# A change to a kernel

A Trainium2 kernel in raw Bass. Each change is traced through the code before it is run; then its result is given, and at the end why.

## The inputs

From the reference program:

~~~python
D_MODEL = 1024
BATCH = 1
SEQ = 512
DEPTH = 1
HGRN_KDIM = 128
HGRN_VDIM = 128
HGRN_HEADS = D_MODEL // HGRN_KDIM
HGRN_WIDTH = HGRN_HEADS * HGRN_KDIM
GLA_CHUNK = 64
SG_CHUNK = 128
SG_GROUP_CH = 128
SG_GROUPS = D_MODEL // SG_GROUP_CH
SG_WIDTH = SG_GROUPS * SG_GROUP_CH
IN_SPLITS = (HGRN_WIDTH, HGRN_WIDTH, HGRN_WIDTH, HGRN_WIDTH, HGRN_WIDTH,
             SG_WIDTH, SG_WIDTH, SG_WIDTH, D_MODEL, D_MODEL)
IN_WIDTH = 5 * HGRN_WIDTH + 3 * SG_WIDTH + 2 * D_MODEL
RMS_EPS = 1e-6
LN_EPS = 1e-5
LB_FLOOR = 1e-20
DEPTH_2 = 2
GRID_W = 64
CTX_LEN = 256
N_MIXERS = 2
BLK = 128
WINDOW = 128
ROPE_BASE = 10000.0
EPS = 1e-6
NEG_INF = -1e30
A_HEADS = 16
A_KV_HEADS = 4
A_GROUP = A_HEADS // A_KV_HEADS
A_HEAD_DIM = 64
A_WIDTH = A_HEADS * A_HEAD_DIM
A_KV_WIDTH = A_KV_HEADS * A_HEAD_DIM
A_IN = A_WIDTH + 2 * A_KV_WIDTH + A_WIDTH
B_HEADS = 16
B_NOPE = 64
B_ROPE = 32
B_V = 64
B_Q_RANK = 256
B_KV_RANK = 128
B_WIDTH = B_HEADS * B_V
_drawn_inputs = setup_inputs
def setup_inputs(seed=0):
    out = dict(first_inputs(seed))
    for name, value in second_inputs(seed + 1).items():
        if name != "x":
            out[name + "_2"] = value
    return out
def setup_inputs(seed=0):
    import zlib
    import numpy as np
    out = dict(_drawn_inputs(seed))
    spreads = {}
    factors = {'gnorm_w': 3.68,
     'ln_w': 5.623,
     'ln_b': 8.0,
     'b_s': 3.073,
     'norm_g_0_2': 8.0,
     'ada_b_0_2': 3.962,
     'a_sinks_0_2': 8.0,
     'norm_g_1_2': 8.0,
     'ada_b_1_2': 5.299,
     'b_q_norm_1_2': 8.0,
     'b_kv_norm_1_2': 8.0}
    for name, (base, spread) in spreads.items():
        noise = np.random.default_rng([zlib.crc32(name.encode()), seed]).standard_normal(out[name].shape)
        drawn = base * np.exp(spread * noise) if base else spread * noise
        out[name] = __import__('jax').numpy.asarray(drawn.astype(out[name].dtype))
    for name, factor in factors.items():
        out[name] = (out[name] * factor).astype(out[name].dtype)
    return out
~~~

## The kernel

This version passes the check below. Parts that the changes do not touch are left out, as marked.

~~~python
import concourse.bass as bass
from concourse import mybir
from contextlib import ExitStack
F32 = mybir.dt.float32
F32R = mybir.dt.float32r
U8 = mybir.dt.uint8
ACT = mybir.ActivationFunctionType
ALU = mybir.AluOpType
AX = mybir.AxisListType
P = 128
D = 1024
KT = D // P
S = 512
NT = S // P
C = 256
# ... lines 16 to 18 left out
STRIP = 256
# ... lines 20 to 38 left out
B_QK = B_NOPE + B_ROPE
ALL = C + S
NC = C // P
BLK = 128
NEG_INF = -1e30
EPS = 1e-6
class Phase:
    def __init__(self, before, iters, strips, counted=True):
# ... lines 47 to 52 left out
        self.t0 = before.t0 + before.iters * before.per if before else 0
        assert len(strips) % 2 == 0 and len(self.split) % 2 == 0
        self.last = before.strips[-2:] if before else ()
# ... lines 56 to 68 left out
def block_kernel(nc, t):
    ctx = ExitStack()
    with ctx:
# ... lines 72 to 83 left out
        w_hi = at("w_hi", [P, 2, 2048], F32R, r_w)
        w_lo = at("w_lo", [P, 2, 2048], F32R, r_w + 16 * KB)
# ... lines 86 to 117 left out
        tmp = at("tmp", [P, 4, S], F32, r_tmp)
# ... lines 119 to 182 left out
        b_hi = at("b_hi", [P, KT, S], F32R, r_h)
        b_lo = at("b_lo", [P, KT, S], F32R, r_vs)
# ... lines 185 to 201 left out
        out_tok = at("out_tok", [P, NT, D], F32, r_yb)
        f_g = at("f_g", [P, KT, S], F32, r_s)
        f_sum = at("f_sum", [P, S], F32, r_tmp + 4 * KB)
        f_inv = at("f_inv", [P, 3, NT], F32, region(64))
        x_again = at("x_again", [P, NT, D], F32, r_s)
        x1T = xT
        ones = at("ones", [P, P], F32, region(512))
# ... lines 209 to 220 left out
        def cols(name):
            a, n = ROW[name]
            return vec[:, a:a + n]
# ... lines 224 to 249 left out
        ps = ctx.enter_context(nc.psum_tensor("ps", [P, 8, S], F32))
# ... lines 251 to 255 left out
        s_proj = sem("s_proj")
# ... lines 257 to 261 left out
        s_free = sem("s_free")
# ... lines 263 to 392 left out
        s_fg = sem("s_fg")
        s_fsq = sem("s_fsq")
        s_fsum = sem("s_fsum")
        s_fstat = sem("s_fstat")
        s_finv = sem("s_finv")
        s_froot = sem("s_froot")
        s_ft = sem("s_ft")
        s_fcp = sem("s_fcp")
        s_fe = [sem("s_fe0"), sem("s_fe1")]
        s_dve = sem("s_dve")
        s_out = sem("s_out")
        block = ctx.enter_context(nc.Block())
        w_in = t["w_in"][0, :, :].rearrange("(k p) n -> p k n", p=P)
        IN = {n: i * D for i, n in enumerate(
# ... lines 407 to 415 left out
        outs = Phase(merge, KT // 4, OUT_STRIPS)
        a_q = Phase(outs, 2, ("q", "q"))
        a_kv = Phase(a_q, 1, ("k", "v"))
        a_g = Phase(a_kv, 2, ("g", "g"))
        a_out = Phase(a_g, 2, ("o", "o"))
        b_in = Phase(a_out, 1, ("cq", "kv"))
        b_g = Phase(b_in, 2, ("g", "g"))
        b_v = Phase(b_g, 1, ("v", "v"), counted=False)
# ... lines 424 to 429 stand in the diff
            return list(range(NC)) + (list(range(max(i - 1, NC), min(i + 2, NC + NT))) if i >= NC else [])
        QUADS = [(g, i) for g in range(A_KV) for i in range(NC + NT)]
        BLOCKS = [[(g, b) for b in quad_blocks(i)] for g, i in QUADS]
        FIRST = [sum(len(b) for b in BLOCKS[:x]) for x in range(A_QUADS + 1)]
        def key_parts(k, i):
            n, lo = P * len(quad_blocks(i)), max(i - 1, NC) * P
            if i < NC or lo == C:
                parts = [(c, k[:, c:min(c + S, n)]) for c in range(0, n, S)]
# ... lines 438 to 441 left out
        def k_of(a, slot, n=STRIP):
            return a[:, slot, 0:KT * n].rearrange("p (k n) -> p k n", k=KT)
        @block.sync
        def _(sp):
            sp.dma_start(ident[:, :], t["ident"]).then_inc(s_const, 16)
            for n in range(NT):
                sp.dma_start(x_tok[:, n, :], t["x"][0, n * P:(n + 1) * P, :]).then_inc(s_x[n], 16)
            sp.dma_start(k_of(raw, 0), w_in[:, :, IN[HEAD_STRIPS[0]]:IN[HEAD_STRIPS[0]] + STRIP]).then_inc(s_raw[0], 32)
            def load(ph, it, s, src):
                n = ph.n(it, s)
                if s >= 2 or ph.last or not (isinstance(it, int) and it == 0):
# ... lines 453 to 455 left out
                    if kinds[0] == "ada":
                        sp.wait_ge(s_ada, ph.a(it, s) - (2 - splits) + 1)
                    else:
                        sp.wait_ge(s_lo, ph.k(it, s) - splits + 1)
                for dst, part in src:
                    sp.dma_start(dst, part).then_inc(s_raw[s % 2], 16 * (2 // len(src)))
            def heads_it(it, s0=0):
                for s, kind in list(enumerate(HEAD_STRIPS))[s0:]:
# ... lines 464 to 468 left out
                    load(heads, it, s, [(k_of(raw, s % 2), src)])
            sp.dma_start(wsT[:, :, :], t["w_s"][0, :, :, :].rearrange("g t s -> t g s")).then_inc(s_ws, 16)
            sp.dma_start(masks_f[:, :, :], t["masks"].rearrange("l p s -> p l s")).then_inc(s_mskf, 16)
            heads_it(0, 1)
            sp.dma_start(bs_all[:, :, :].rearrange("p g t -> p (g t)"), t["b_s"].rearrange("o g t -> o (g t)").partition_broadcast(P)).then_inc(s_lnp, 16)
            for it in range(1, PAIRS):
                heads_it(it)
            for it in range(gates.iters):
                for s in range(2):
                    g = 2 * it + s
                    load(gates, it, s, [(k_of(raw, s)[:, :, h * P:(h + 1) * P],
                                         w_in[:, :, IN[n] + g * P:IN[n] + (g + 1) * P]) for h, n in enumerate(("u", "gb"))])
            def merge_it(it):
                c = it * STRIP
                for s, kind in enumerate(MERGE_STRIPS):
# ... lines 484 to 488 left out
                    if (it, s) in MERGE_LOAD:
                        n = MERGE_LOAD[it, s]
                        if n == 0:
                            sp.wait_ge(s_yal, KT)
                        if n >= 2:
                            sp.wait_ge(s_ada, merge.a0 + 16 * (n - 1))
                        sp.dma_start(k_of(ada_w, n % 2), ada1[:, :, (4 + n) * STRIP:(5 + n) * STRIP]).then_inc(s_aw[n % 2], 16)
            merge_it(0)
            sp.wait_ge(s_yb, GCH)
            sp.wait_ge(s_mix, GCH)
            sp.dma_start(x_again[:, :, :], t["x"][0, :, :].rearrange("(n p) d -> p n d", p=P)).then_inc(s_x2, 16)
            for it in range(1, merge.iters):
                merge_it(it)
            for it in range(outs.iters):
                for s in range(2):
                    load(outs, it, s, [(k_of(raw, s % 2), w_out[:, :, (2 * it + s) * STRIP:(2 * it + s + 1) * STRIP])])
                    if not (it or s):
                        sp.wait_ge(s_proj, merge.t(merge.iters - 1, MERGE_STRIPS.index("pa")) + 2)
                        sp.dma_start(c_tok[:, :, :], t["ctx_2"][0, :, :].rearrange("(n p) d -> p n d", p=P)).then_inc(s_in2, 16)
            sp.wait_ge(s_xt, 2 * KT)
            sp.dma_start(cos_a[:, :], t["cos_a"]).then_inc(s_taba, 16)
            sp.dma_start(sin_a[:, :], t["sin_a"]).then_inc(s_taba, 16)
            sp.dma_start(sink8[:, :], t["a_sinks_0_2"].partition_broadcast(P)).then_inc(s_taba, 16)
            def cols_of(w, c, n=STRIP):
                return w.rearrange("(k p) n -> p k n", p=P)[:, :, c:c + n]
            def plain(ph, w, c0):
                for it in range(ph.iters):
                    for s in range(2):
                        load(ph, it, s, [(k_of(raw, s % 2), cols_of(w, c0 + (2 * it + s) * STRIP))])
# ... lines 518 to 520 left out
            sp.wait_ge(s_free, a_g.t0)
            sp.dma_start(mask_a[:, :], t["mask_a"]).then_inc(s_mska, 16)
            def out_strip(n):
                load(a_out, n // 2, n % 2, [(k_of(raw, n % 2), cols_of(t["a_w_o_0_2"], n * STRIP))])
            out_strip(0)
            for g in range(1, A_KV):
                if g == 2:
                    sp.wait_ge(s_asc, 4 * (NC + NT))
                    out_strip(1)
                    out_strip(2)
                for half in range(2):
                    low, up_ = slice(half * A_HD, (half + 1) * A_HD), slice((1 - half) * A_HD, (2 - half) * A_HD)
                    sp.wait_ge(s_aql, 2 * (g - 1) + half + 1)
                    dst = q_sk[g][:, :, :].rearrange("p (m h) s -> p m h s", h=2)[up_, :, half, :]
                    sp.dma_start(dst.bitcast(F32), q_all[low, 2 * g:2 * g + 2, :]).then_inc(s_aqd, 16)
            sp.wait_ge(s_apv, FIRST[A_QUADS])
            sp.dma_start(cos_b[0:B_QK, :], t["cos_b"]).then_inc(s_tabb, 16)
            sp.dma_start(sin_b[0:B_QK, :], t["sin_b"]).then_inc(s_tabb, 16)
            for n in range(4):
                sp.dma_start(cos_b[B_QK + 8 * n:B_QK + 8 * n + 8, :],
                             t["sin_b"][B_NOPE + 8 * (n ^ 1):B_NOPE + 8 * (n ^ 1) + 8, :]).then_inc(s_tabb, 16)
            out_strip(3)
            load(b_in, 0, 0, [(k_of(raw, 0), cols_of(t["b_w_in_1_2"], 0))])
            load(b_in, 0, 1, [(k_of(raw, 1, B_KVR + B_ROPE), cols_of(t["b_w_in_1_2"], B_QR, B_KVR + B_ROPE))])
            plain(b_g, t["b_w_in_1_2"], B_QR + B_KVR + B_ROPE)
            for s in range(2):
                load(b_v, 0, s, [(raw[:, s, 0:D], t["b_w_ukv_1_2"][:, s * D:(s + 1) * D])])
            uq = t["b_w_uq_1_2"].rearrange("(k p) n -> p k n", p=P)
            for m in range(B_HEADS // 2):
                if m >= 2:
                    sp.wait_ge(s_lo, b_up.k0 + m - 1)
                src = uq[:, :, 2 * m * B_QK:(2 * m + 2) * B_QK].rearrange("p k (h c) -> p k h c", h=2)
                dst = raw[:, m % 2, UP:UP + 4 * P].rearrange("p (k h c) -> p k h c", k=2, h=2)
                for h in range(2):
                    sp.dma_start(dst[:, :, h, 0:B_QK], src[:, :, h, :]).then_inc(s_rup[m % 2], 16)
                    sp.dma_start(dst[:, :, h, B_QK:P], src[:, :, h, B_NOPE:B_QK]).then_inc(s_rup[m % 2], 16)
# ... lines 557 to 566 stand in the diff
                act.wait_ge(s_raw[s % 2], 16 * ph.n(it, s) + 32 - 16 * (s % 2))
                done = ph.t(it, s) - 2
                if used:
                    act.wait_ge(*used)
                elif not (isinstance(done, int) and done <= 0):
                    act.wait_ge(s_proj, done)
                nc.scalar.activation(w_hi[:, ph.w(s), c], raw[:, s % 2, c], ACT.Copy).then_inc(s_hi, 1)
            for name, (a, n) in ROW.items():
# ... lines 575 to 578 left out
            for n, name in enumerate(("ln_w", "ln_b")):
                act.dma_start(ln_rows[n * GCH:(n + 1) * GCH, :], t[name].rearrange("a b -> (a b)").rearrange("(k p) -> k p", p=P)).then_inc(s_const, 16)
            act.wait_ge(s_ones, 1)
            nc.scalar.activation(x0_st[:, 2, :], ones[:, 0:NT], ACT.Sqrt).then_inc(s_warm, 1)
            def hi_half(n):
                c = slice(n * D, (n + 1) * D)
                nc.scalar.activation(w_hi[:, 0, c], raw[:, 0, c], ACT.Copy).then_inc((s_hi0, s_hi)[n], 1)
            for n in range(NT):
                act.wait_ge(s_x[n], 16)
                nc.scalar.activation(xT[:, 2 * n:2 * n + 2, :].rearrange("p a s -> p (a s)"), x_tok[:, n, :], ACT.Square,
# ... lines 589 to 591 left out
            nc.scalar.activation(x0_st[:, 2, :], x0_st[:, 1, :], ACT.Sqrt).then_inc(s_rs, 1)
            act.wait_ge(s_rs, 1)
            for n in range(2, NT):
                nc.scalar.activation(x_tok[:, n, :], x_tok[:, n, :], ACT.Copy, scale=x0_st[:, 2, n:n + 1]).then_inc(s_xsa, 1)
# ... lines 596 to 599 left out
            for k in range(KT):
                act.wait_ge(s_xt, k + 1)
                nc.scalar.activation(h_hi[:, k, :], ps[:, k, :], ACT.Copy, scale=cols("norm_w")[:, k:k + 1]).then_inc(s_hh, 1)
            def set_up():
                act.wait_ge(s_wst, 1)
                nc.scalar.activation(wsT[:, :, :].rearrange("p g s -> p (g s)"), ps[:, 4:6, :].rearrange("p a s -> p (a s)"), ACT.Copy).then_inc(s_wst, 1)
# ... lines 606 to 608 left out
            def ada_part(ph, it, s, bank):
                act.wait_ge(s_ada, ph.a(it, s) + 1)
                nc.scalar.activation(ada_mid(ph, it, s)[:, :], ps[:, bank, 0:STRIP], ACT.Copy).then_inc(s_adasb, 1)
            def ada_out(ph, it, s, bank):
                act.wait_ge(s_adasum, ph.a(it, s) + 1)
                nc.scalar.activation(ada[:, bass.ds(4 * ph.a(it, s), 4)], ps[:, bank, STRIP:STRIP + 4],
                                     ACT.Copy).then_inc(s_adaev, 1)
            def head_tiles(it, first):
                sig = 13 * it
                for s, kind in enumerate(HEAD_STRIPS):
# ... lines 619 to 625 left out
                    for j in range(2):
# ... lines 627 to 629 left out
                        act.wait_ge(s_proj, heads.t(it, s) + j + 1)
                        bank, a, b = ps[:, j, :], tmp[:, 2 * j, :], tmp[:, 2 * j + 1, :]
                        if kind != "i" and not (first and s == 0):
                            act.wait_ge(s_free, heads.t(it, s) + j - 1)
                        if kind == "v":
                            nc.scalar.activation(a, bank, ACT.Square).then_inc(s_sig, 1)
# ... lines 636 to 639 left out
                        elif kind in ("ff", "fb"):
                            nc.scalar.activation(a, bank, ACT.Sigmoid)
                            nc.scalar.activation(b, bank, ACT.Sigmoid, scale=-1.0).then_inc(s_sig, 1)
                        elif kind in ("q", "ga"):
                            nc.scalar.activation(a, bank, ACT.Sigmoid).then_inc(s_sig, 1)
# ... lines 645 to 648 left out
                        if (s, j) in HEAD_ADA:
                            if first and s == 1:
                                act.wait_ge(s_wsum, 1)
                                nc.scalar.activation(ws_sum[:, :, :].rearrange("p g s -> p (g s)"), ps[:, 4:6, :].rearrange("p a s -> p (a s)"),
                                                     ACT.Copy).then_inc(s_wsum, 1)
# ... lines 654 to 668 left out
            def gla_act(g, tt):
                if tt == 0:
                    act.wait_ge(s_ks, g + 1)
                    act.wait_ge(s_y, g + 1)
                    nc.scalar.activation(kb[:, :, :], kb_new[:, :, :], ACT.Copy).then_inc(s_kcopy, 1)
# ... lines 674 to 677 left out
                    nc.scalar.activation(a_diag[:, :, :, :].rearrange("p h n s -> p (h n s)"),
                                         ps[:, 2:4, :].rearrange("p a s -> p (a s)"), ACT.Copy).then_inc(s_gcp_act, 1)
                if tt == 7:
                    act.wait_ge(s_gla, 13 * g + 9)
                    nc.scalar.activation(a_128[:, :, :, :].rearrange("p h n s -> p (h n s)"),
                                         ps[:, 2:4, :].rearrange("p a s -> p (a s)"), ACT.Copy).then_inc(s_gcp_act, 1)
                if tt == 8:
                    act.wait_ge(s_gla, 13 * g + 10)
                    nc.scalar.activation(a_256[:, :, :, :].rearrange("p h n s -> p (h n s)"),
                                         ps[:, 2:6, :].rearrange("p a s -> p (a s)"), ACT.Copy).then_inc(s_gcp_act, 1)
                if tt == 9:
                    act.wait_ge(s_gla, 13 * g + 11)
                    nc.scalar.activation(qf[:, :, :], ps[:, 2:4, :], ACT.Square).then_inc(s_osq, 1)
                if tt == 10:
                    act.wait_ge(s_gms, g + 1)
                    nc.scalar.activation(g_ms[:, 0, :], g_ms[:, 1, :], ACT.Sqrt).then_inc(s_grs, 1)
                    act.wait_ge(s_grs, 2 * g + 1)
                    nc.scalar.activation(qb[:, :, :].rearrange("p h (n c) -> p (h n) c", c=P),
                                         g_ms[:, 0, :].unsqueeze(2).to_broadcast([P, 2 * NT, P]), ACT.Copy).then_inc(s_grs, 1)
# ... lines 697 to 699 left out
            def split_y(g):
                act.wait_ge(s_yb, g + 1)
                nc.scalar.activation(yb_hi[:, g, :], tmp[:, 3, :], ACT.Copy).then_inc(s_ybh, 1)
            g_last = PAIRS - 1
            for g in range(GCH):
                it, s = g // 2, g % 2
                for j in range(2):
# ... lines 707 to 710 left out
                    if tt == 0:
                        act.wait_ge(s_ln, 1)
                        nc.scalar.activation(v_rstd[:, :], v_stat[:, :, 1], ACT.Sqrt).then_inc(s_ln, 1)
                    act.wait_ge(s_proj, gates.t(it, s) + j + 1)
                    if j == 0:
                        act.wait_ge(s_free, gates.t(it, s) - 1)
                        nc.scalar.activation(tmp[:, 0, :], ps[:, 0, :], ACT.Square).then_inc(s_sigg, 1)
# ... lines 718 to 721 left out
                        nc.scalar.activation(tmp[:, 0, :], tmp[:, 1, :], ACT.Sigmoid).then_inc(s_sigg, 1)
                        if g:
                            split_y(g - 1)
                    else:
                        act.wait_ge(s_free, gates.t(it, s))
                        nc.scalar.activation(tmp[:, 2, :], ps[:, 1, :], ACT.Sigmoid).then_inc(s_sigg, 1)
# ... lines 728 to 730 left out
            def merge_act(it):
                for s, kind in enumerate(MERGE_STRIPS):
# ... lines 733 to 739 left out
                    if it == 0 and kind == "ma":
                        act.wait_ge(s_y, PAIRS + 1)
                        for k in range(KT):
                            nc.scalar.activation(ya_hi[:, k, :], y_a[:, k, :], ACT.Copy).then_inc(s_yah, 1)
                    if it == 0 and kind == "mb":
                        act.wait_ge(s_ybl, GCH)
                    for j in range(2):
                        if kind in ("ma", "mb"):
                            act.wait_ge(s_proj, merge.t(it, s) + j + 1)
                            act.wait_ge(s_free, merge.t(it, s) + j - 1)
                            nc.scalar.activation(tmp[:, 2 * x + j, :], ps[:, j, :], ACT.Sigmoid).then_inc(s_sigm, 1)
                        if (it, 2 * s + j) in MERGE_SUM:
                            a = merge.a0 + MERGE_SUM[it, 2 * s + j]
                            act.wait_ge(s_adasum, a + 1)
                            nc.scalar.activation(ada[:, 4 * a:4 * a + 4], ps[:, 7, STRIP:STRIP + 4], ACT.Copy).then_inc(s_adaev, 1)
            for it in range(0, merge.iters):
                merge_act(it)
            def merged_hi(*tiles):
                for k in tiles:
                    act.wait_ge(s_m, k // 2 + 1)
                    nc.scalar.activation(h_hi[:, k, :], merged[:, k, :], ACT.Copy).then_inc(s_mh, 1)
# ... lines 761 to 781 left out
            def mod_hi(i, k, n, high, layer, o):
                shift = ada[:, 48 * layer + 2 * k + o:48 * layer + 2 * k + o + 1]
                src, scale = tmp[:, 2 + i % 2, 0:n], mods[:, o, k:k + 1]
# ... lines 785 to 801 left out
            nc.scalar.activation(c_st[:, 2, :], c_st[:, 1, :], ACT.Sqrt).then_inc(s_croot, 1)
# ... lines 803 to 815 left out
            nc.scalar.activation(x_st[:, 2, :, :], x_st[:, 1, :, :], ACT.Sqrt).then_inc(s_xroot, 1)
# ... lines 817 to 820 left out
            def gate_sig(ph, it, s, j, ctx_):
                act.wait_ge(s_proj, ph.t(it, s) + j + 1)
# ... lines 823 to 828 left out
            def a_stage(g, piece):
                if piece == 0:
                    if g >= 2:
                        act.wait_ge(s_asc, 4 * (NC + NT) * (g - 1))
                    nc.scalar.activation(kh_sk[g][:, :], k_all[:, g, :], ACT.Copy).then_inc(s_akh, 1)
                else:
                    half = piece - 1
                    heads_of = q_sk[g][:, :, :].rearrange("p (m h) s -> p m h s", h=2)
                    r = slice(half * A_HD, (half + 1) * A_HD)
                    nc.scalar.activation(heads_of[r, :, half, :], q_all[r, 2 * g:2 * g + 2, :], ACT.Copy).then_inc(s_aqh, 1)
# ... lines 839 to 865 left out
            def a_even(c):
# ... lines 867 to 869 left out
                nc.scalar.activation(pT[c % 4][:, :], ps[:, 4, :], ACT.Copy).then_inc(s_aph, 1)
            def a_split(g):
                act.wait_ge(s_akl, A_KV)
                act.wait_ge(s_aout, (NC + NT) * (g + 1))
                for k in (2 * g, 2 * g + 1):
                    nc.scalar.activation(a_hi(k), q_all[:, k, :], ACT.Copy).then_inc(s_agh, 1)
# ... lines 876 to 894 left out
            def e_square(k):
                act.wait_ge(s_free, a_out.t0 + k + 1)
# ... lines 897 to 899 left out
                nc.scalar.activation(e_csq[:, k % 2, :] if k else e_csum[:, :], xcT[:, k, :], ACT.Square).then_inc(s_esq, 1)
# ... lines 901 to 913 left out
            nc.scalar.activation(e_st[:, 2, :], e_st[:, 1, :], ACT.Sqrt).then_inc(s_eroot, 1)
            for k in range(KT):
                mod_hi(2 * KT + k, k, S, h_hi[:, k, :], 1, 0)
            for j in range(2):
                act.wait_ge(s_free, b_in.t0 + j + 1)
                nc.scalar.activation(q_sq[:, j, :], cq[:, j, :], ACT.Square).then_inc(s_qsq, 1)
# ... lines 920 to 924 left out
            nc.scalar.activation(q_st[:, 2, :], q_st[:, 1, :], ACT.Sqrt).then_inc(s_qroot, 1)
            act.wait_ge(s_free, b_in.t0 + 3)
            nc.scalar.activation(kv_sq[:, :], ckv[:, :], ACT.Square).then_inc(s_kvsq, 1)
            for j in range(2):
                act.wait_ge(s_mt, 4 * KT + j + 1)
                nc.scalar.activation(cq_hi[:, j, :], ps[:, 6 + j, :], ACT.Copy).then_inc(s_mhi, 1)
            hi(b_g, 0, 1)
            act.wait_ge(s_kvinv, 1)
            nc.scalar.activation(kv_st[:, 2, :], kv_st[:, 1, :], ACT.Sqrt).then_inc(s_kvroot, 1)
            seq = order([b_g])
            for n, (ph, it, s) in enumerate(seq):
# ... lines 936 to 941 left out
                if n == 0:
                    act.wait_ge(s_mt, 4 * KT + 3)
                    nc.scalar.activation(ckv_hi[:, :], ps[:, 6:8, :].rearrange("p a s -> p (a s)")[:, 0:ALL], ACT.Copy).then_inc(s_mhi, 1)
            hi(b_v, 0, 1, (s_proj, b_v.t0), slice(0, UP))
            def up_hi(m):
# ... lines 947 to 949 left out
                c = slice(UP, UP + 6 * P)
                nc.scalar.activation(w_hi[:, m % 2, c], raw[:, m % 2, c], ACT.Copy).then_inc(s_hi, 1)
            def b_exp(x, u):
                act.wait_ge(s_bmax, 4 * x + u + 1)
                n = 4 * x + u
                nc.scalar.activation(prob_b[n % 8][:, :], prob_b[n % 8][:, :], ACT.Exp, bias=m_neg[:, n:n + 1], scale=-1.0,
                                     accum_out=p_sum[:, n:n + 1]).then_inc(s_bexp, 1)
            def b_copy(c):
# ... lines 958 to 960 left out
                nc.scalar.activation(pT_b[c % 4][:, :], ps[:, 4 + c % 2, :], ACT.Copy).then_inc(s_bcp, 1)
            def b_split(j):
                act.wait_ge(s_bout, 2 * j + 2)
                nc.scalar.activation(b_hi[:, j, :], g_lat[:, j, :], ACT.Copy).then_inc(s_boh, 1)
            up_hi(0)
            for nv in range(1, 2 * B_KEYS, 2):
                act.wait_ge(s_vp, nv + 1)
                nc.scalar.activation(vb[:, nv % B_KEYS, nv // B_KEYS * S:(nv // B_KEYS + 1) * S], ps[:, 1, :],
                                     ACT.Copy).then_inc(s_vba, 1)
                if nv == 1:
                    up_hi(1)
            for x in range(B_QUADS + 1):
# ... lines 973 to 984 left out
                if x >= B_QUADS - 3 and x < B_QUADS - 1:
                    n = x - (B_QUADS - 3)
                    hi(b_out, 0, n, (s_up, 6 * (7 + n)))
            b_split(KT - 1)
            nc.scalar.activation(f_inv[:, 0, :], ones[:, 0:NT], ACT.Sqrt)
            for k in range(KT):
                if k in (2, 4):
                    hi(b_out, 1, k // 2 - 1)
                if k == NT + 1:
# ... lines 994 to 1010 stand in the diff
                pool.wait_ge(s_hi, ph.k(it, s) + 1)
                for a in range(c.start, c.stop, S):
                    p = slice(a, min(a + S, c.stop))
                    last = nc.gpsimd.tensor_tensor(w_lo[:, ph.w(s), p], raw[:, s % 2, p], w_hi[:, ph.w(s), p].bitcast(F32),
                                                   ALU.subtract)
                last.then_inc(s_lo, 1)
            nc.gpsimd.memset(cT[:, :], 0.0).then_inc(s_czero, 1)
            nc.gpsimd.memset(ones[:, :], 1.0).then_inc(s_ones, 1)
            for n in range(2):
                c = slice(n * D, (n + 1) * D)
                pool.wait_ge((s_hi0, s_hi)[n], 1)
                nc.gpsimd.tensor_tensor(w_lo[:, 0, c], raw[:, 0, c], w_hi[:, 0, c].bitcast(F32),
# ... lines 1023 to 1030 left out
            def split_y(g):
                pool.wait_ge(s_ybh, g + 1)
                nc.gpsimd.tensor_tensor(yb_lo[:, g, :], tmp[:, 3, :], yb_hi[:, g, :].bitcast(F32), ALU.subtract).then_inc(s_ybl, 1)
# ... lines 1034 to 1041 left out
            def ya_low(*tiles):
                for k in tiles:
                    pool.wait_ge(s_yah, k + 1)
                    nc.gpsimd.tensor_tensor(ya_lo[:, k, :], y_a[:, k, :], ya_hi[:, k, :].bitcast(F32), ALU.subtract).then_inc(s_yal, 1)
            for it in range(0, merge.iters):
                for x, s in enumerate(merge.split[1:]):
# ... lines 1048 to 1071 left out
            def q_low(g, half):
                heads_of = q_sk[g][:, :, :].rearrange("p (m h) s -> p m h s", h=2)
                r = slice(half * A_HD, (half + 1) * A_HD)
                pool.wait_ge(s_aqh, 2 * g + half + 1)
                pool.wait_ge(s_asum, (NC + NT) * (g - 1) + half + 3)
# ... lines 1077 to 1134 left out
            def b_split(j):
                pool.wait_ge(s_boh, j + 1)
                nc.gpsimd.tensor_tensor(b_lo[:, j, :], g_lat[:, j, :], b_hi[:, j, :].bitcast(F32), ALU.subtract).then_inc(s_bol, 1)
# ... lines 1138 to 1152 left out
        def _(dve):
            v = nc.vector
            chain = {"n": 0}
            def link(ins):
                chain["n"] = chain["n"] + 1
                ins.then_inc(s_dve, 1)
                dve.wait_ge(s_dve, chain["n"])
# ... lines 1160 to 1162 left out
            v.reciprocal(x0_st[:, 1, :], x0_st[:, 1, :]).then_inc(s_ms, 1)
# ... lines 1164 to 1174 left out
            def set_up():
# ... lines 1176 to 1190 left out
                v.tensor_reduce(pick2[:, :], pairs, AX.X, ALU.add).then_inc(s_setup, 1)
# ... lines 1192 to 1225 left out
            def gla_keep(g, l):
                bank = 2 + 2 * (l % 2)
# ... lines 1228 to 1242 left out
            def head_tiles(it, first):
                g = it - 1
                sig = 12 * it
                for x, s in enumerate(heads.split):
                    kind = HEAD_STRIPS[s]
                    for j in range(2):
# ... lines 1249 to 1263 left out
                        bank, a, b = ps[:, j, :], tmp[:, 2 * j, :], tmp[:, 2 * j + 1, :]
# ... lines 1265 to 1491 left out
            st = ps[:, 2, 4 * NT:6 * NT].rearrange("p (n a) -> p n a", a=2)
# ... lines 1493 to 1575 left out
            def a_inverse(x):
                u = 4 * x
                dve.wait_ge(s_asums, x + 1)
                v.reciprocal(r_inv[:, u:u + 4], r_inv[:, u:u + 4]).then_inc(s_ainv, 1)
            def a_done(x):
# ... lines 1581 to 1584 left out
                bank = ps[:, 6 + x % 2, :].rearrange("p (a m q) -> p a m q", a=2, m=2)
# ... lines 1586 to 1589 left out
            dve.wait_ge(s_free, a_out.t0)
# ... lines 1591 to 1615 left out
            for k in range(KT):
                j = k % 2
                dve.wait_ge(s_proj, a_out.t0 + k + 1)
# ... lines 1619 to 1623 left out
            ada_b = modulation(1, "norm_g_1_2")
            dve.wait_ge(s_estat, 1)
            st = ps[:, 5, 2 * (NT + NC):3 * (NT + NC)]
            link(v.tensor_reduce(st, ps[:, 5, 0:2 * (NT + NC)].rearrange("p (a c) -> p c a", a=2), AX.X, ALU.add))
            link(v.tensor_scalar(st, st, 1.0 / D, EPS, ALU.mult, ALU.add))
            v.reciprocal(e_st[:, 1, :], st).then_inc(s_einv, 1)
            dve.wait_ge(s_espread, 1)
            modulate(2 * KT, range(KT), x1T, S, ada_b, 0, ps[:, 4, :], h_lo, h_hi)
            for j in range(2):
                dve.wait_ge(s_proj, b_in.t0 + j + 1)
# ... lines 1634 to 1636 left out
            st = ps[:, 4, 2 * NT:3 * NT]
            link(v.tensor_reduce(st, ps[:, 4, 0:2 * NT].rearrange("p (a c) -> p c a", a=2), AX.X, ALU.add))
            link(v.tensor_scalar(st, st, 1.0 / B_QR, EPS, ALU.mult, ALU.add))
            v.reciprocal(q_st[:, 1, :], st).then_inc(s_qinv, 1)
            dve.wait_ge(s_proj, b_in.t0 + 3)
            v.tensor_copy(ckv[:, C:ALL], ps[:, 2, :])
            v.tensor_copy(ckv[:, 0:C], ps[:, 0, 0:C]).then_inc(s_free, 1)
            dve.wait_ge(s_proj, b_in.t0 + 4)
# ... lines 1645 to 1653 left out
            st = ps[:, 5, NT + NC:2 * (NT + NC)]
            link(v.tensor_scalar(st, ps[:, 5, 0:NT + NC], 1.0 / B_KVR, EPS, ALU.mult, ALU.add))
            v.reciprocal(kv_st[:, 1, :], st).then_inc(s_kvinv, 1)
# ... lines 1657 to 1688 left out
            dve.wait_ge(s_free, b_v.t0)
            both = slice(B_NOPE, P)
# ... lines 1691 to 1709 left out
            def b_max(x, u):
# ... lines 1711 to 1715 left out
                v.tensor_tensor_reduce(out=prob_b[n % 8][:, :], in0=src, in1=no_mask[:, 0:1].to_broadcast([P, ALL]),
                                       scale=-float(B_QK) ** -0.5, scalar=-NEG_INF, op0=ALU.add, op1=ALU.min,
                                       accum_out=m_neg[:, n:n + 1]).then_inc(s_bmax, 1)
            def b_inverse(x):
                dve.wait_ge(s_bexp, 4 * x + 4)
                v.reciprocal(r_inv[:, 4 * x:4 * x + 4], p_sum[:, 4 * x:4 * x + 4]).then_inc(s_binv, 1)
# ... lines 1722 to 1728 left out
            for x in range(B_QUADS + 2):
                for u in range(4):
                    if x < B_QUADS:
                        b_max(x, u)
                    if u == 1 and x >= 2:
                        b_done(x - 2)
                    if u == 1 and 1 <= x <= B_QUADS:
                        b_inverse(x - 1)
# ... lines 1737 to 1761 stand in the diff
            pe.wait_ge(s_const, N_CONST)
            nc.tensor.transpose(ps[:, 7, P:P + 2 * GCH], ln_rows[0:2 * GCH, :], ident[0:2 * GCH, 0:2 * GCH])
            nc.tensor.transpose(ps[:, 7, 0:VROWS], vec_rows[0:VROWS, :], ident[0:VROWS, 0:VROWS]).then_inc(s_vt, 1)
            for a in range(2):
                pe.wait_ge(s_xsd, a + 1)
                pe.wait_ge(s_xsa, a + 1)
                for k in range(KT):
                    if a == 0 and k == KT - 1:
# ... lines 1770 to 1779 left out
            def first_tile():
                pe.wait_ge(s_ones, 1)
                pe.wait_ge(s_lo0, 1)
                wh, wl = k_of(w_hi, 0), k_of(w_lo, 0)
                for k in range(KT):
# ... lines 1785 to 1787 left out
                    mm(ps[:, 0, :], wh[:, k, 0:P], h_hi[:, k, :], start=(k == 0), stop=False)
                    mm(ps[:, 0, :], wh[:, k, 0:P], h_lo[:, k, :], start=False, stop=False)
                    last = mm(ps[:, 0, :], wl[:, k, 0:P], h_hi[:, k, :], start=False, stop=(k == KT - 1))
                last.then_inc(s_proj, 1)
            def weight_sums():
                pe.wait_ge(s_wst, 2)
                for a in range(2):
                    last = mm(ps[:, 4 + a, :], ones[:, :], wsT[:, 4 * a:4 * a + 4, :].rearrange("p g s -> p (g s)"), start=True, stop=True)
                last.then_inc(s_wsum, 1)
            def project(ph, it, s, j, tok, xh=h_hi, xl=h_lo, ready=None):
                pe.wait_ge(s_lo, ph.k(it, s) + 1)
                t0 = ph.t(it, s) + j
                if not (isinstance(t0, int) and t0 < 2):
                    pe.wait_ge(s_free, t0 - 1)
                wh, wl = k_of(w_hi, ph.w(s)), k_of(w_lo, ph.w(s))
                if tok:
                    for n in range(2):
                        tk = slice((2 * j + n) * P, (2 * j + n + 1) * P)
                        out = ps[:, j, n * STRIP:(n + 1) * STRIP]
                        for k in range(KT):
                            mm(out, h_hi[:, k, tk], wh[:, k, :], start=(k == 0), stop=False)
                            mm(out, h_hi[:, k, tk], wl[:, k, :], start=False, stop=False)
                            last = mm(out, h_lo[:, k, tk], wh[:, k, :], start=False, stop=(k == KT - 1))
# ... lines 1811 to 1818 left out
                last.then_inc(s_proj, 1)
# ... lines 1820 to 2003 left out
            def project2(ph, it, s, j, lat, ctx_, c, kt=KT, k_n=STRIP, ready=None):
                pe.wait_ge(s_lo, ph.k(it, s) + 1)
                pe.wait_ge(s_free, ph.t(it, s) + j - 1)
                wh, wl = k_of(w_hi, s % 2, k_n), k_of(w_lo, s % 2, k_n)
# ... lines 2008 to 2021 left out
            def weigh3(out, ph, s, c, x, k, kt=KT, k_n=STRIP):
                wh, wl = k_of(w_hi, s % 2, k_n), k_of(w_lo, s % 2, k_n)
# ... lines 2024 to 2027 left out
            def half(j, n=P):
# ... lines 2029 to 2059 left out
            for j in range(2):
                pe.wait_ge(s_lo, a_kv.k(0, 1) + 1)
                pe.wait_ge(s_free, a_kv.t(0, 1) + j - 1)
                wh, wl = k_of(w_hi, 1), k_of(w_lo, 1)
# ... lines 2064 to 2134 left out
            for it in range(2):
                for s in range(2):
                    for j in range(2):
                        pe.wait_ge(s_lo, a_out.k(it, s) + 1)
                        pe.wait_ge(s_free, a_out.t(it, s) + j - 1)
                        wh, wl, c = k_of(w_hi, s), k_of(w_lo, s), slice(j * P, (j + 1) * P)
# ... lines 2141 to 2148 left out
                        last.then_inc(s_proj, 1)
            pe.wait_ge(s_free, b_in.t0)
# ... lines 2151 to 2164 left out
            for k in range(KT):
                pe.wait_ge(s_mlo, 2 * KT + k + 1)
                for j in range(2):
                    last = weigh3(ps[:, j, :], b_in, 0, half(j), H, k)
                    if k == KT - 1:
                        last.then_inc(s_proj, 1)
# ... lines 2171 to 2180 left out
            for j in range(2):
                pe.wait_ge(s_free, b_in.t0 + j + 1)
                for k in range(KT):
                    last = weigh3(ps[:, j, 0:C], b_in, 1, half(j, B_ROPE), HC, k, k_n=B_KVR + B_ROPE)
                last.then_inc(s_proj, 1)
# ... lines 2186 to 2224 left out
            for nv in range(2 * B_KEYS):
# ... lines 2226 to 2230 left out
                else:
                    pe.wait_ge(s_free, b_v.t0)
# ... lines 2233 to 2236 left out
                mm(out, ckv_lo[:, tk], v_cols(w_hi, s), start=False, stop=True).then_inc(s_vp, 1)
# ... lines 2238 to 2262 left out
            def b_weigh(x, b):
# ... lines 2264 to 2267 left out
                for half in range(2):
                    h = 2 * (x // 2) + half
                    last = mm(ps[half * B_V:(half + 1) * B_V, 6, 0:C], vb[:, b, h * B_V:(h + 1) * B_V],
                              pT_b[c % 4][:, half * C:(half + 1) * C], start=(b == 0), stop=(b == B_KEYS - 1))
# ... lines 2272 to 2280 left out
            for x in range(B_QUADS + 1):
# ... lines 2282 to 2290 left out
                    if x and b:
                        b_weigh(x - 1, b - 2)
                        b_weigh(x - 1, b - 1)
                if x < B_QUADS - 1:
                    b_scores(x + 1, 0)
                    b_scores(x + 1, 1)
                if x:
                    b_weigh(x - 1, B_KEYS - 2)
# ... lines 2299 to 2327 stand in the diff
    i = np.arange(P)
    masks = np.zeros((7, P, P), np.float32)
    for l in range(7):
        b = 2 ** l
        masks[l] = (i[:, None] // (2 * b) == i[None, :] // (2 * b)) & (i[:, None] // b != i[None, :] // b)
    row, col = np.arange(S) // 64, np.arange(S) % 64
    def rotary(dim, heads, ahead=0):
        nf = dim // 4
        inv = np.float32(10000.0) ** (-np.arange(nf, dtype=np.float32) / np.float32(nf))
# ... lines 2337 to 2339 left out
        cos = np.concatenate([np.ones((ahead, S), np.float32), np.cos(ang).T])
# ... lines 2341 to 2349 left out
OUT_SHAPE = (1, S, D)
# ... lines 2351 to 2365 left out
~~~

## The check

Each version is built for the chip and then run in the instruction-level simulator with its race detector on. The run must end, and the outputs must be finite and agree with the reference within bounds. A version can fail by a data race, a semaphore race, a deadlock, NaN or inf, wrong values, a read of memory that it has not written, or a refusal by the build. The simulator fills memory that was never written with NaN and refuses most reads of bytes that still belong to an earlier tile.

## Change 1, to the kernel above

~~~diff
--- before.py
+++ after.py
@@ -424,6 +424,7 @@
         b_up = Phase(b_v, B_HEADS // 4, ("up", "up"), counted=False)
         b_out = Phase(b_up, 2, ("o", "o"))
         b_out.n0 -= B_HEADS // 2
+        TOK_HALVES = (slice(0, C), slice(C, 2 * C))
         def flat(x):
             return x[:, :, :].rearrange("p h s -> p (h s)")
         def quad_blocks(i):
@@ -557,10 +558,10 @@
                 sp.dma_start(raw[:, m % 2, UP + 4 * P:UP + 6 * P], t["b_w_ukv_1_2"][:, 2 * m * P:(2 * m + 2) * P]).then_inc(s_rup[m % 2], 16)
             plain(b_out, t["b_w_o_1_2"], 0)
             for n in range(NT):
-                for h in range(2):
-                    sp.wait_ge(s_fe[h], n + 1)
-                    sp.dma_start(t["out"][0, n * P:(n + 1) * P, h * S:(h + 1) * S], out_tok[:, n, h * S:(h + 1) * S]).then_inc(s_out, 16)
-            sp.wait_ge(s_out, 32 * NT)
+                sp.wait_ge(s_fe[0], n + 1)
+                sp.wait_ge(s_fe[1], n + 1)
+                sp.dma_start(t["out"][0, n * P:(n + 1) * P, :], out_tok[:, n, :]).then_inc(s_out, 16)
+            sp.wait_ge(s_out, 16 * NT)
         @block.scalar
         def _(act):
             def hi(ph, it, s, used=None, c=slice(0, 2 * D)):
@@ -994,17 +995,19 @@
                     act.wait_ge(s_ft, 1)
                     for n in range(NT):
                         nc.scalar.activation(out_tok[:, n, 0:S], ps[:, 2 + n, :], ACT.Copy).then_inc(s_fcp, 1)
-                act.wait_ge(s_free, b_out.t0 + k + 1)
                 if k >= 3:
                     act.wait_ge(s_fsum, k - 2)
-                nc.scalar.activation(tmp[:, k % 2, :] if k else f_sum[:, :], x1T[:, k, :], ACT.Square).then_inc(s_fsq, 1)
-            act.wait_ge(s_finv, 1)
-            nc.scalar.activation(f_inv[:, 2, :], f_inv[:, 1, :], ACT.Sqrt).then_inc(s_froot, 1)
-            act.wait_ge(s_froot, 1)
+                for c in ((slice(0, S),) if k < KT - 1 else TOK_HALVES):
+                    act.wait_ge(s_free, b_out.t0 + k + 1 + c.start // C)
+                    nc.scalar.activation(tmp[:, k % 2, c] if k else f_sum[:, :], x1T[:, k, c], ACT.Square).then_inc(s_fsq, 1)
             act.wait_ge(s_fcp, NT)
-            for n in range(NT):
-                half = out_tok[:, n, 0:S]
-                nc.scalar.activation(half, half, ACT.Copy, scale=f_inv[:, 2, n:n + 1]).then_inc(s_fe[0], 1)
+            for x in range(2):
+                act.wait_ge(s_finv, x + 1)
+                nc.scalar.activation(f_inv[:, 2, 2 * x:2 * x + 2], f_inv[:, 1, 2 * x:2 * x + 2], ACT.Sqrt).then_inc(s_froot, 1)
+                act.wait_ge(s_froot, x + 1)
+                for n in (2 * x, 2 * x + 1):
+                    half = out_tok[:, n, 0:S]
+                    nc.scalar.activation(half, half, ACT.Copy, scale=f_inv[:, 2, n:n + 1]).then_inc(s_fe[0], 1)
         @block.gpsimd
         def _(pool):
             def lo(ph, it, s, c=slice(0, 2 * D)):
@@ -1737,25 +1740,28 @@
                     if u and x < B_QUADS - 2:
                         up(x + 2, u - 1)
             for k in range(KT):
-                dve.wait_ge(s_proj, b_out.t0 + k + 1)
-                v.scalar_tensor_tensor(x1T[:, k, :], ps[:, k % 2, :], ada_b[:, 2, k, 0:1], x1T[:, k, :],
-                                       ALU.mult, ALU.add).then_inc(s_free, 1)
-                dve.wait_ge(s_free, b_out.t0 + k + 1)
-                v.tensor_scalar(f_g[:, k, :], x1T[:, k, :], cols("final_g_2")[:, k:k + 1], None, ALU.mult).then_inc(s_fg, 1)
+                for c in ((slice(0, S),) if k < KT - 1 else TOK_HALVES):
+                    tile = b_out.t0 + k + 1 + c.start // C
+                    dve.wait_ge(s_proj, tile)
+                    v.scalar_tensor_tensor(x1T[:, k, c], ps[:, k % 2, c], ada_b[:, 2, k, 0:1], x1T[:, k, c],
+                                           ALU.mult, ALU.add).then_inc(s_free, 1)
+                    dve.wait_ge(s_free, tile)
+                    v.tensor_scalar(f_g[:, k, c], x1T[:, k, c], cols("final_g_2")[:, k:k + 1], None, ALU.mult).then_inc(s_fg, 1)
                 if 1 <= k < KT - 1:
                     dve.wait_ge(s_fsq, k + 1)
                     if k >= 2:
                         dve.wait_ge(s_fsum, k - 1)
                     v.tensor_tensor(f_sum[:, :], f_sum[:, :], tmp[:, k % 2, :], ALU.add).then_inc(s_fsum, 1)
-            dve.wait_ge(s_fstat, 1)
-            st = ps[:, 4, 2 * NT:3 * NT]
-            link(v.tensor_reduce(st, ps[:, 4, 0:2 * NT].rearrange("p (a n) -> p n a", a=2), AX.X, ALU.add))
-            link(v.tensor_scalar(st, st, 1.0 / D, EPS, ALU.mult, ALU.add))
-            v.reciprocal(f_inv[:, 1, :], st).then_inc(s_finv, 1)
-            dve.wait_ge(s_froot, 1)
-            dve.wait_ge(s_ft, 2)
-            for n in range(NT):
-                v.tensor_scalar(out_tok[:, n, S:2 * S], ps[:, (6, 7, 2, 3)[n], :], f_inv[:, 2, n:n + 1], None, ALU.mult).then_inc(s_fe[1], 1)
+            for x in range(2):
+                dve.wait_ge(s_fstat, x + 1)
+                st = ps[:, 4, 8 + 2 * x:10 + 2 * x]
+                link(v.tensor_reduce(st, ps[:, 4, 4 * x:4 * x + 4].rearrange("p (n a) -> p n a", a=2), AX.X, ALU.add))
+                link(v.tensor_scalar(st, st, 1.0 / D, EPS, ALU.mult, ALU.add))
+                v.reciprocal(f_inv[:, 1, 2 * x:2 * x + 2], st).then_inc(s_finv, 1)
+                dve.wait_ge(s_froot, x + 1)
+                dve.wait_ge(s_ft, 2 + x)
+                for n in (2 * x, 2 * x + 1):
+                    v.tensor_scalar(out_tok[:, n, S:2 * S], ps[:, (6, 7, 2, 3)[n], :], f_inv[:, 2, n:n + 1], None, ALU.mult).then_inc(s_fe[1], 1)
         @block.tensor
         def _(pe):
             mm = nc.tensor.matmul
@@ -2299,29 +2305,47 @@
                     b_weigh(x - 1, B_KEYS - 1)
                     b_spread(x - 1)
             pe.wait_ge(s_bmax, 4 * B_QUADS)
-            def f_turn(k):
-                pe.wait_ge(s_fg, k + 1)
+            def f_turn(k, tiles=range(NT)):
+                pe.wait_ge(s_fg, k + 1 + tiles[0] // 2)
                 if k == NT:
                     pe.wait_ge(s_fcp, 2)
-                for n in range(NT):
+                for n in tiles:
                     bank = 2 + n if k < NT else (6, 7, 2, 3)[n]
                     last = nc.tensor.transpose(ps[:, bank, k % NT * P:(k % NT + 1) * P], f_g[:, k, n * P:(n + 1) * P], ident[:, :])
                 if k % NT == NT - 1:
                     last.then_inc(s_ft, 1)
-            for k in range(KT):
+            for k in range(KT - 1):
                 it, s, j = k // 4, k // 2 % 2, k % 2
                 project(b_out, it, s, j, False, b_hi, b_lo, (s_bol, 0) if k == 0 else None)
                 if k:
                     f_turn(k - 1)
-            pe.wait_ge(s_fsum, KT - 2)
-            pe.wait_ge(s_fcp, NT)
-            for n in range(NT):
-                mm(ps[:, 4, n:n + 1], f_sum[:, n * P:(n + 1) * P], ones[:, 0:1], start=True, stop=True)
-            pe.wait_ge(s_fsq, KT)
-            for n in range(NT):
-                last = mm(ps[:, 4, NT + n:NT + n + 1], tmp[:, (KT - 1) % 2, n * P:(n + 1) * P], ones[:, 0:1], start=True, stop=True)
-            last.then_inc(s_fstat, 1)
-            f_turn(KT - 1)
+            def f_square(n, a, x):
+                return mm(ps[:, 4, 2 * n + a:2 * n + a + 1], x[:, n * P:(n + 1) * P], ones[:, 0:1], start=True, stop=True)
+            pe.wait_ge(s_free, b_out.t0 + KT - 2)
+            wh, wl, c = k_of(w_hi, 1), k_of(w_lo, 1), slice(P, 2 * P)
+            for x, r in enumerate(TOK_HALVES):
+                for k in range(KT):
+                    mm(ps[:, 1, r], wh[:, k, c], b_hi[:, k, r], start=(k == 0), stop=False)
+                    mm(ps[:, 1, r], wh[:, k, c], b_lo[:, k, r], start=False, stop=False)
+                    last = mm(ps[:, 1, r], wl[:, k, c], b_hi[:, k, r], start=False, stop=(k == KT - 1))
+                last.then_inc(s_proj, 1)
+                if x == 0:
+                    f_turn(KT - 2)
+                    pe.wait_ge(s_fsum, KT - 2)
+                    pe.wait_ge(s_fcp, NT)
+                    for n in range(NT):
+                        f_square(n, 0, f_sum)
+                else:
+                    pe.wait_ge(s_fsq, KT)
+                    for n in (0, 1):
+                        last = f_square(n, 1, tmp[:, (KT - 1) % 2, :])
+                    last.then_inc(s_fstat, 1)
+                    f_turn(KT - 1, range(0, 2))
+                    pe.wait_ge(s_fsq, KT + 1)
+                    for n in (2, 3):
+                        last = f_square(n, 1, tmp[:, (KT - 1) % 2, :])
+                    last.then_inc(s_fstat, 1)
+                    f_turn(KT - 1, range(2, 4))
 NSPLIT_H = sum(s != "ada" for s in HEAD_STRIPS)
 def tables():
     import numpy as np
~~~

### Trace

1. The hunks in order.
 - `TOK_HALVES` is new: slices 0:256 and 256:512.
 - SP: one full-row store per n after both `s_fe` waits; the final wait becomes 64.
 - ACT: the k=7 square is cut in two, with `s_fsq` reaching 9. The root and scaling run in two rounds over `f_inv` columns 0:2 and 2:4.
 - DVE: k=7 is cut in two in bank 1, `x1T`, `f_g`, `s_free` and `s_fg`. Statistics run in two rounds in bank 4, st at columns 8:10 and 10:12.
 - PE: `f_turn` takes tiles. The last projection is inlined in two halves of bank 1. The squares land at bank 4 column 2n+a, and `s_fstat` reaches 2, `s_ft` 3.

2. Store. `sp.wait_ge(s_fe[0], n + 1)` and the same on `s_fe[1]` cover both column halves of `out_tok[:, n, :]`. ACT raises `s_fe[0]` in order n=0..3, and DVE likewise `s_fe[1]`. Four DMAs of 16 give 64 = 16*NT. All sixteen parts of all four are needed for 64, so the sharing is harmless.

3. ACT squares. k=0 writes `f_sum`; k=1..6 write `tmp[:, k % 2]`. At k=7 `s_fsum >= 5` shows that DVE has added k=5 out of `tmp[:, 1]`. The halves wait for `s_free` t0+8 and t0+9, DVE's two updates of `x1T[:, 7, c]`. `s_fsq` then goes 8, 9. The `s_free` wait now stands inside the loop, but each square still has its own. DVE's waits `k + 1` for k up to 6 ask at most 7, unchanged in meaning.

4. DVE k=7. The tile numbers are t0+8 and t0+9; PE posts `s_proj` once per half, so both arrive. Each half waits for its own `s_free` before reading `x1T`. `s_fg` gives 8 and 9, and `f_turn` asks k+1+tiles[0]//2: 8 for tiles 0,1 and 9 for 2,3. For whole turns tiles[0] is 0, as before.

5. Could the inlined projection lose a wait? `project` at k=7 asked `s_lo` for (1,1), and k=6 already asked that for the same strip. Bank 1 was last read by tile k=5, giving `s_free` t0+6; `pe.wait_ge(s_free, b_out.t0 + KT - 2)` is t0+6. Slot 1 and columns P:2P are j=1 of strip 1; the body of `Phase.w` is left out, so slot 1 is taken as consistent with two slots. `b_hi`/`b_lo` were awaited at k=0, whose exact counting is left out.

6. Does `start=True` in the second half spoil the first? The Trainium skill's PSUM page says that it clears written bits over the bank but not data. Half 0 has had its `stop` and needs no more adding, so its values survive.

7. Is bank 1 shared by two engines at that time? After half 0, PE posts `s_proj` t0+8 and DVE may read `ps[:, 1, 0:256]`. PE goes on to write `ps[:, 1, 256:512]`. Waits between on PE: `s_fg >= 7`, `s_fsum >= 6`, `s_fcp >= 4`. All are met by DVE's k=6 or ACT's k=5 work. None needs `s_free` t0+8, which marks that read finished. The bytes are disjoint, but bank and all four quadrants are the same. The PSUM page states that a TensorE write against a VectorE read in one bank × quadrant collides even at disjoint columns, and asks for semaphore guarding by bank. Nothing orders these two; four transposes and four one-column matmuls merely give DVE some time.

8. Bank 4, same question. `s_fstat` 1 releases DVE's `tensor_reduce` of `ps[:, 4, 0:4]`, then writes and reads of columns 8:10. PE next does `f_turn(7, 0..1)`, needing `s_fg >= 8`, waits `s_fsq >= 9`, and writes columns 5 and 7 of bank 4. `s_fsq` 9 needs `s_free` t0+9, raised before DVE's last `f_g` and before its first reduction. So PE's writes have no wait on the reduce, the scalar op or the reciprocal. This is a second unordered pair in one bank, and VectorE writes are involved as well. On timing it is closer: ACT's half square runs beside DVE's last `f_g`, after which both sides head for bank 4.

9. Turns. Banks 6,7 get `s_ft` 2 and banks 2,3 get 3. DVE asks 2+x, reading 6,7 in round 0 and 2,3 in round 1, so it never reads a bank that PE is still filling. Here bank separation holds.

10. Statistics arithmetic. Column 2n+a for n=2x,2x+1 is 4x..4x+3, and `"p (n a) -> p n a"` reduced on X adds a=0 and a=1. All eight columns are written before their reads: a=0 under half 0, a=1 before `s_fstat` x+1. Destinations 8:12 do not touch 0:8. The results are right.

11. Cycle search. PE reaches `s_fstat` 1 without DVE's round 0; ACT finishes both squares before asking `s_finv` 1; `s_froot` 1 then frees DVE. `s_fsq` 9 needs `s_proj` t0+9, already posted. Round 2 has the same shape. No cycle appears. `f_inv` row 2 columns 2:4 are written while DVE reads 0:2, disjoint SBUF.

12. Weighing. Counts, values and progress come out sound. The faults are the two unordered same-bank pairs: bank 1 first, bank 4 after it. Missing order is certain in both; an actual overlap depends on timing, and a detector that compares only bytes would let them by. The forecast is a PSUM bank conflict, with a pass as the alternative.

Verdict before the run: it fails with a data race (chance of passing: 40 in 100).

### Result

The version failed with a data race.

~~~text
PsumBankConflict: PSUM bank conflict (core 0): DVE READ(ps) and the earlier PE WRITE(ps) both use PSUM bank 1, partitions 0-31, and nothing orders them: the earlier instruction is PE instruction #7528 and engine DVE is only synchronized with PE instructions through #7512.
Prior Instruction I-14782 :  PE Matmult out=[dt.float32@ps_set+768:[[4096, 128], [1, 256]]] in=[dt.float32r@b_lo_171_set+1280:[[4096, 128], [1, 256]], dt.float32r@w_hi_50_set+2688:[[4096, 128], [1, 128]]] start_tensor_calc=False stop_tensor_calc=False tile_size=(128, 128) tile_position=(0, 0) 
Current Instruction I-5880 : DVE TensorScalarPtr wait:S[s_proj]>=152 out=[dt.float32@xT_76_set+3584:[[4096, 128], [1, 256]]] in=[dt.float32@ps_set+512:[[4096, 128], [1, 256]], dt.float32@ada_203_set+94:[[96, 128], [1, 1]], dt.float32@xT_76_set+3584:[[4096, 128], [1, 256]]] op0=AluOpType.mult reverse0=False op1=AluOpType.add reverse1=False apply_transpose=False is_tensor_scalar_addr=False is_scalar_tensor_tensor=True is_tensor_tensor_scan=False negate_second_output=False  update:S[s_free]++1
~~~

## Trying a fix

Step 7 found this: the DVE read waiting for `s_proj` 152 takes `ps` bank 1, columns 0:256, while PE #7528 writes columns 256:512; DVE is synchronized only through #7512. Each half needs its own bank. Step 8's bank 4 pair needs the same separation by round.

~~~diff
--- before.py
+++ after.py
@@ -1744,5 +1744,5 @@
                     tile = b_out.t0 + k + 1 + c.start // C
                     dve.wait_ge(s_proj, tile)
-                    v.scalar_tensor_tensor(x1T[:, k, c], ps[:, k % 2, c], ada_b[:, 2, k, 0:1], x1T[:, k, c],
+                    v.scalar_tensor_tensor(x1T[:, k, c], ps[:, (k + c.start // C) % 2, c], ada_b[:, 2, k, 0:1], x1T[:, k, c],
                                            ALU.mult, ALU.add).then_inc(s_free, 1)
                     dve.wait_ge(s_free, tile)
@@ -1755,6 +1755,6 @@
             for x in range(2):
                 dve.wait_ge(s_fstat, x + 1)
-                st = ps[:, 4, 8 + 2 * x:10 + 2 * x]
-                link(v.tensor_reduce(st, ps[:, 4, 4 * x:4 * x + 4].rearrange("p (n a) -> p n a", a=2), AX.X, ALU.add))
+                st = ps[:, 4 + x, 8 + 2 * x:10 + 2 * x]
+                link(v.tensor_reduce(st, ps[:, 4 + x, 4 * x:4 * x + 4].rearrange("p (n a) -> p n a", a=2), AX.X, ALU.add))
                 link(v.tensor_scalar(st, st, 1.0 / D, EPS, ALU.mult, ALU.add))
                 v.reciprocal(f_inv[:, 1, 2 * x:2 * x + 2], st).then_inc(s_finv, 1)
@@ -2321,12 +2321,12 @@
                     f_turn(k - 1)
             def f_square(n, a, x):
-                return mm(ps[:, 4, 2 * n + a:2 * n + a + 1], x[:, n * P:(n + 1) * P], ones[:, 0:1], start=True, stop=True)
-            pe.wait_ge(s_free, b_out.t0 + KT - 2)
+                return mm(ps[:, 4 + n // 2, 2 * n + a:2 * n + a + 1], x[:, n * P:(n + 1) * P], ones[:, 0:1], start=True, stop=True)
             wh, wl, c = k_of(w_hi, 1), k_of(w_lo, 1), slice(P, 2 * P)
             for x, r in enumerate(TOK_HALVES):
+                pe.wait_ge(s_free, b_out.t0 + KT - 2 + x)
                 for k in range(KT):
-                    mm(ps[:, 1, r], wh[:, k, c], b_hi[:, k, r], start=(k == 0), stop=False)
-                    mm(ps[:, 1, r], wh[:, k, c], b_lo[:, k, r], start=False, stop=False)
-                    last = mm(ps[:, 1, r], wl[:, k, c], b_hi[:, k, r], start=False, stop=(k == KT - 1))
+                    mm(ps[:, 1 - x, r], wh[:, k, c], b_hi[:, k, r], start=(k == 0), stop=False)
+                    mm(ps[:, 1 - x, r], wh[:, k, c], b_lo[:, k, r], start=False, stop=False)
+                    last = mm(ps[:, 1 - x, r], wl[:, k, c], b_hi[:, k, r], start=False, stop=(k == KT - 1))
                 last.then_inc(s_proj, 1)
                 if x == 0:
~~~

Half 1 goes to bank 0 once `s_free` t0+7 shows tile 6 read, so DVE may read bank 1 meanwhile. Round 1's squares and statistics go to bank 5, and PE leaves bank 4 before `s_fstat` 1. No count changes. The new risk is an earlier user of bank 5 in left-out attention lines; its copies are likely awaited by `b_weigh`. A pass is favoured. Chance of passing: 88 in 100.

The patched version passed the check.

The pass confirms that banks 1 and 0 for the halves and banks 4 and 5 for the rounds satisfy the check, though not each hunk alone, and not on a chip. This cures both sharings and keeps every overlap. The `s_free` wait at `x` 1 adds no order: `f_turn(KT - 2)` already waits for `s_fg` 7. The risk named before the run was misplaced: bank 5's last earlier user is printed. `f_turn` for k 0 to 3 writes banks 2 to 5 in both versions, ACT's copy of `ps[:, 2 + n, :]` at n=3 reads bank 5, and PE waits for `s_fcp` NT before the first square.

## Why change 1 failed

The Trainium skill's PSUM page decides it: guard by bank × quadrant, not by address. Before the change, one `s_proj` increment followed each whole tile, the next tile used the other bank, and one `s_fstat` followed every bank 4 write.

On a chip the pair is a real hazard: if the accesses overlap, the page gives `PSUM_COLLISION` and mostly wrong read data, even at disjoint columns. Whether they overlap in a given run is timing (not run).

The trace in hindsight. The forecast was right. Step 7 decided it. Recounted: the awaited `s_proj` value is t0+8, so t0 is 144. PE #7512 fits the last matmul of half 0: four transposes, four one-column matmuls and eight matmuls of half 1 lead to #7528.

One remark is false, without effect on the verdict: step 11 says that `f_inv` row 2 columns 2:4 are written while DVE reads 0:2. ACT writes 2:4 only after `s_finv` 2, which DVE posts after its round-0 scaling in program order, so those reads come first.

Step 5 rested on the left-out `Phase.w`; the message's `w_hi` operand offset 2688 equals 2048+5·128, slot 1, k=2, columns from P, which agrees with it. The exact `s_bol` count stays unseen.

Step 12's doubt about a byte-only detector is settled: the check goes by bank. Step 8's second pair, in bank 4, was never reached by the message; the patched version does not have it, since round 1 now uses bank 5.

To carry over. When a PSUM tile is split so that one engine may start on the first part while TensorE writes the second, check that the parts lie in different banks (or quadrants), or that a wait orders the read before the later write; disjoint columns are not enough.
